# A change to a kernel

A Trainium2 kernel in Tile. Each change is traced through the code before it is run; then its result is given, and at the end why.

## The inputs

From the reference program:

~~~python
D_MODEL = 1024
BATCH = 1
SEQ = 128
DEPTH = 1
DEC_BATCH = 1
DEC_SEQ = 512
PAST_LEN = 128
GRID_W = 64
EPS = 1e-6
CONV_W = 3
N_BRANCH = 4
D_A = 256
H_B = 4
DK_B = 64
DV_B = 64
DQK_B = H_B * DK_B
D_B = H_B * DV_B
HGRN_CHUNK = 32
H_C = 4
HD_C = 64
D_C = H_C * HD_C
NA_ROWS = 8
NA_COLS = 16
NA_QCB = NA_COLS
NA_KCB = 2 * NA_COLS
G_D = 4
D_D = 256
CHUNK_D = 128
D_FF = 2816
IN_SIZES = (D_A, D_A, D_A, DQK_B, DQK_B, DQK_B, D_B, D_B, D_C, D_C, D_C, D_D, D_D)
W_IN = sum(IN_SIZES)
IN_SPLITS = tuple(int(s) for s in np.cumsum(IN_SIZES)[:-1])
kernel_name = 'hybrid_gated_mixers_diffusion_step'
_drawn_inputs = setup_inputs
def setup_inputs(seed: int = 0) -> dict:
    key = jax.random.key(seed)
    ks = jax.random.split(key, 32)
    f32 = jnp.float32
    D = D_MODEL
    def nrm(i, shape, scale):
        return jax.random.normal(ks[i], shape, f32) * scale
    return {
        'x_prompt': nrm(0, (BATCH, SEQ, D), 1.0),
        'x_sample': nrm(1, (DEC_BATCH, DEC_SEQ, D), 1.0),
        'cache_k': nrm(2, (DEC_BATCH, DEPTH, H_C, PAST_LEN, HD_C), 1.0),
        'cache_v': nrm(3, (DEC_BATCH, DEPTH, H_C, PAST_LEN, HD_C), 1.0),
        'state_hgrn': nrm(4, (DEC_BATCH, DEPTH, 2, H_B, DK_B, DV_B), 0.5),
        'c': nrm(5, (DEC_BATCH, D), 1.0),
        'c_ctx': nrm(6, (D,), 1.0),
        'norm1_g': 1.0 + nrm(7, (DEPTH, D), 0.05),
        'norm2_g': 1.0 + nrm(8, (DEPTH, D), 0.05),
        'w_ada': nrm(9, (DEPTH, D, 6 * D), 0.5 * D ** -0.5),
        'b_ada': nrm(10, (DEPTH, 6 * D), 0.01),
        'w_in': nrm(11, (DEPTH, D, W_IN), D ** -0.5),
        'conv_a_w': nrm(12, (DEPTH, CONV_W, D_A), CONV_W ** -0.5),
        'conv_a_b': nrm(13, (DEPTH, D_A), 0.01),
        'hgrn_lb': nrm(14, (DEPTH, 2, DQK_B), 0.5),
        'hgrn_norm_g': 1.0 + nrm(15, (DEPTH, D_B), 0.05),
        'na_rpb': nrm(16, (DEPTH, H_C, 2 * NA_ROWS - 1, 2 * NA_COLS - 1), 0.1),
        'gmlp_norm_g': 1.0 + nrm(17, (DEPTH, D_D), 0.05),
        'gmlp_ws': nrm(18, (DEPTH, G_D, CHUNK_D, CHUNK_D), CHUNK_D ** -0.5),
        'gmlp_b': 1.0 + nrm(19, (DEPTH, G_D, CHUNK_D), 0.05),
        'w_br_a': nrm(20, (DEPTH, D_A, D), D_A ** -0.5),
        'w_br_b': nrm(21, (DEPTH, D_B, D), D_B ** -0.5),
        'w_br_c': nrm(22, (DEPTH, D_C, D), D_C ** -0.5),
        'w_br_d': nrm(23, (DEPTH, D_D, D), D_D ** -0.5),
        'w_gate': nrm(24, (DEPTH, D, N_BRANCH * D), D ** -0.5),
        'b_gate': nrm(25, (DEPTH, N_BRANCH * D), 0.01),
        'w_o': nrm(26, (DEPTH, D, D), D ** -0.5),
        'w_up': nrm(27, (DEPTH, D, 2 * D_FF), D ** -0.5),
        'ffn_conv_w': nrm(28, (DEPTH, CONV_W, 2 * D_FF), CONV_W ** -0.5),
        'ffn_conv_b': nrm(29, (DEPTH, 2 * D_FF), 0.01),
        'w_down': nrm(30, (DEPTH, D_FF, D), D_FF ** -0.5),
        'final_norm_g': 1.0 + nrm(31, (D,), 0.05),
    }
def setup_inputs(seed=0):
    import zlib
    import numpy as np
    out = dict(_drawn_inputs(seed))
    spreads = {}
    factors = {'cache_k': 5.01,
     'cache_v': 4.28,
     'state_hgrn': 8.0,
     'norm2_g': 3.999,
     'b_ada': 3.288,
     'conv_a_b': 47.643,
     'hgrn_norm_g': 8.0,
     'na_rpb': 64.0,
     'gmlp_norm_g': 6.602,
     'gmlp_b': 6.509,
     'b_gate': 8.0,
     'ffn_conv_b': 8.0}
    for name, (base, spread) in spreads.items():
        noise = np.random.default_rng([zlib.crc32(name.encode()), seed]).standard_normal(out[name].shape)
        drawn = base * np.exp(spread * noise) if base else spread * noise
        out[name] = __import__('jax').numpy.asarray(drawn.astype(out[name].dtype))
    for name, factor in factors.items():
        out[name] = (out[name] * factor).astype(out[name].dtype)
    return out
~~~

## The kernel

This version passes the check below. Parts that the changes do not touch are left out, as marked.

~~~python
from contextlib import ExitStack
import numpy as np
import concourse.bass as bass
import concourse.tile as tile
from concourse import mybir
from concourse._compat import with_exitstack
F32 = mybir.dt.float32
F32R = mybir.dt.float32r
U8 = mybir.dt.uint8
AF = mybir.ActivationFunctionType
ALU = mybir.AluOpType
AX = mybir.AxisListType
P = 128
HD = [4, 5, 2.1, 7, 2.2, 1.4, 1.5, 5, 2.0, 2, 11]
NPAIR = 22
# ... lines 16 to 22 left out
wl0b xa1 AT2 Q01 rd2 Q02 xb1 m12 m02 ha1 xa2 P10 hb1 A3 xb2 lo1 lb3 P20 ha2 hb2 Q10 P11 lo2 ad3 P12
wh1b AT3 wh2b wl1b Q20 A4 rd3 wl2b P21 m13 ad4 m03 P22 xa3 AT4 A5 xb3 ha3 rd4 hb3 P30 m14 ad5 m04
Q11 lo3 xa4 AT5 Q12 P31 rd5 xb4 ha4 A6 m15 m05 hb4 xa5 lo4 P40 ad6 P32 xb5 ha5 A7 hb5 lo5 Q21 Q22
ad7 AT6 AT7 rd6 P41 rd7 m16 P42 m17 m06 m07 xa6 Q30 Q31 Q32 xa7 ha6 P50 P51 xb6 ha7 xb7 hb6 P52 hb7
# ... lines 27 to 32 stand in the diff
D = 1024
EPS = 1e-6
DFF = 2816
NFF = DFF // P
# ... lines 37 to 44 left out
def tile_step(ctx: ExitStack, tc: tile.TileContext, a: dict, outs: list, dbg=None):
    nc = tc.nc
    *o_y, o_ck, o_cv, o_st = outs
    PSUM = bass.MemoryType.PSUM
    const = ctx.enter_context(tc.tile_pool(name="const", bufs=1))
    big = ctx.enter_context(tc.tile_pool(name="big", bufs=1))
    wp = ctx.enter_context(tc.tile_pool(name="wp", bufs=3))
    rp = ctx.enter_context(tc.tile_pool(name="rp", bufs=3))
    gp = ctx.enter_context(tc.tile_pool(name="gp", bufs=4))
    dram = ctx.enter_context(tc.tile_pool(name="dram", bufs=1, space=bass.MemoryType.DRAM))
# ... lines 55 to 62 left out
    def step(j):
        try:
            j[0] = now[0] + (next(j[1]) or 0.0) * j[2]
# ... lines 66 to 76 left out
    def start(gen, delay=0.0, slack=1.0):
        jobs.append([now[0] + delay, gen, slack])
# ... lines 79 to 87 left out
    def nm(s):
        cnt[0] += 1
        return f"{s}_{cnt[0]}"
    def region(tag, shape, dt=F32):
        return big.tile(shape, dt, tag=tag, name=nm(tag))
    def pm():
        return psm.tile([P, 512], F32, tag="m", name=nm("m"))
# ... lines 95 to 106 left out
    ten, vec, pool, act, mm = nc.tensor, nc.vector, nc.gpsimd, nc.scalar.activation, nc.tensor.matmul
    ovec, opool, oact = Ordered(nc.vector), Ordered(nc.gpsimd), Ordered(nc.scalar).activation
    def dump(name, ap):
        if dbg is not None and name in dbg:
# ... lines 111 to 114 left out
    ones = const.tile([P, 32], F32, name="ones")
# ... lines 116 to 122 left out
    neghalf = const.tile([P, 20], F32, name="neghalf")
# ... lines 124 to 143 left out
    def modulate(f, x, eng=vec):
# ... lines 145 to 150 left out
    def ada_cols(fs, tag, homes, gap):
# ... lines 152 to 166 left out
        for f in fs:
            load(f + (1 if tag is not None else 2))
            raw = raws.pop(f)
            junk = gp.tile([P, D], mybir.dt.bfloat16, tag="gt", name=nm("junk"))
# ... lines 171 to 202 left out
    def feat(src, kt=8):
        raw = rp.tile([P, kt, P], F32, tag="raw", name=nm("raw"))
# ... lines 205 to 217 left out
    def rows(src, nk, nc_, tag=None, dma=False):
        raw = rp.tile([P, nk, nc_], F32, tag="raw", name=nm("raw"))
# ... lines 220 to 235 left out
    def gemm_half(o, c, w, k0, ks, kt, rh, rl, ticks=True):
# ... lines 237 to 251 left out
    R = {}
# ... lines 253 to 256 left out
    def evac_in(sec, n, ps):
# ... lines 258 to 283 left out
        elif sec in ("ac", "ax", "ab"):
# ... lines 285 to 298 left out
        elif sec in ("ck", "cq", "cv"):
            if sec == "cv":
                dst = need("G", "CG", [P, 1280])[:, n * T:(n + 1) * T]
            else:
                f = need("F", "CF", [P, 2560])
                o = 0 if sec == "ck" else 1280
                dst = f[:, o + n * T:o + (n + 1) * T]
# ... lines 306 to 308 left out
            for (b, r0, r1) in ((0, 0, 5), (1, 5, 8)):
                src = ps[:, b, 0:(r1 - r0) * 64].rearrange("p (r g c) -> p r g c", g=cg, c=cw)
                act(dv[:, r0:r1], src, AF.Copy, scale=sc)
            act(dst[:, TS:T], ps[:, 1, 192:320], AF.Copy, scale=sc)
    def hgrn():
# ... lines 314 to 356 left out
        for l in range(7):
# ... lines 358 to 365 left out
            W = 64 if l == 6 else 32
            ns = 320 // W
            for s0, par in ([(s_, r) for s_ in range(0, 10, ns) for r in range(2)] if l else ()):
                b = slice(64 * par, 64 * par + 64)
                m = pm()
                for i in range(s0, s0 + ns):
                    for g in range(P // W):
                        d, t0 = (0, W * g) if l < 5 else (1 - g % 2, W * (g ^ 1))
                        t0 += (i % 5) * P
                        k0 = i * P + W * g
# ... lines 376 to 503 left out
    def gmlp():
        du = R["DX0"][:, 0:1280]
        x1 = R["DX1"]
        vg, yt = x1[:, 0:1280], x1[:, 1280:2560]
# ... lines 508 to 547 left out
    def attn():
# ... lines 549 to 638 left out
        def s1(u):
            pr, n, _ = units_[u]
# ... lines 641 to 677 left out
        def s3(u):
            pr, n, _ = units_[u]
# ... lines 680 to 725 left out
    def tok_tile(sec, kh, w):
        if kh == 0:
            g0, g1 = pg(), pg()
            R[sec + "_ps"] = [g0[:, 0, :], g0[:, 1, :], g1[:, 0, :], g1[:, 1, :], pm()]
            if sec == "i":
                dst = need("E", "HE", [P, 2560])[:, 1280:2560]
            else:
                dst = region("X1", [P, 2560])
                R["DX1"] = dst
            R[sec + "_dst"] = dst
        dst = R[sec + "_dst"]
        for t in range(5):
            o = R[sec + "_ps"][t][:, 0:256]
            for k in range(4):
                ts = slice(t * P, (t + 1) * P)
                kx = kh * 4 + k
                for i, (x, h) in enumerate(((xhk, 0), (xlk, 0), (xhk, 1))):
                    mm(o, x(kx)[:, ts], w[:, h, k, :], start=(kx == 0 and i == 0), stop=(kx == 7 and i == 2))
                tick(0.33)
            if kh == 1:
                v = dst[:, t * 256:(t + 1) * 256]
                act(v, o, AF.Copy)
                if sec == "dv":
                    act(dst[:, 1280 + t * 256:1280 + (t + 1) * 256], v, AF.Square,
# ... lines 750 to 761 left out
    hdr = dram.tile([2, P, 4, T], F32, name="hdr")
# ... lines 763 to 766 left out
    ycd = dram.tile([P, 2, 2, T], F32, name="ycd")
    merged = []
    MHT = ["C", "A", "B", "D"]
    mh = {}
    def gate_tile(bi, n, w):
# ... lines 772 to 776 left out
        gt = gp.tile([P, T], F32, tag="gt", name=nm("gt"))
        gc = C_BG + GI[br] * 8 + n
        act(c2(gt), ps[:, :, 0:HC], AF.Sigmoid, bias=p1[:, gc:gc + 1])
        if n == 0:
# ... lines 781 to 786 stand in the diff
        pb = pg()
        gemm(pb, w, 8, 2, lambda k: y[:, 0, k, :], lambda k: y[:, 1, k, :])
        mg = merged[n // 4][:, n % 4, :]
        pbv = pb[:, :, 0:HC]
        if bi == 0:
            vec.tensor_tensor(c2(mg), pbv, c2(gt), ALU.mult)
        else:
            vec.tensor_tensor(c2(gt), pbv, c2(gt), ALU.mult)
            vec.tensor_tensor(mg, mg, gt, ALU.add)
    for bi in range(4):
        for n in range(8):
# ... lines 798 to 800 left out
            def ld_(bi=bi, n=n, br=br):
                return feat(a["w_gate"][GI[br] * 8 + n], 10)
            def cp(w, bi=bi, n=n):
# ... lines 804 to 809 stand in the diff
        nc.sync.dma_start(ycd, R["yc"].bitcast(F32))
        f = [region(t, [P, 2, 4, HC]) for t in "CB"]
        for c in range(2):
            for h in range(2):
                nc.sync.dma_start(f[c][:, h], hdr[h][:, :, c * HC:(c + 1) * HC])
# ... lines 815 to 820 stand in the diff
        for i, h, c in ((1, 0, 0), (2, 1, 0), (4, 1, 1), (3, 0, 1)):
            cs = slice(c * HC, (c + 1) * HC)
            gx["x"][i] = xh[:, 4 * h:4 * h + 4, cs], xl[h][:, :, cs]
        gx["t3"] = a12
        vec.tensor_tensor(a22, a21, a22, ALU.subtract)
        yield 1.5
        vec.tensor_tensor(a21, a11, a21, ALU.subtract)
        yield 1.5
        vec.tensor_tensor(a11, a22, a11, ALU.subtract)
        yield 1.5
        vec.tensor_tensor(a12, a12, a11, ALU.add)
        yield 1.5
        for i, x in ((6, a11), (5, a22), (7, a21)):
# ... lines 834 to 836 left out
    def g_split(i, x):
        h, l = gx["x"][i]
        act(h, x, AF.Copy)
        vec.tensor_tensor(l, x, h.bitcast(F32), ALU.subtract)
    def gp_id(p_):
        return PAIRS[p_]
    def gp_load(p_):
        bi, n = gp_id(p_)
        r = [rp.tile([P, 10, P], F32, tag="raw", name=nm("raw"))]
        r.append(region("G", [P, 10, P]) if p_ % 2 == 0 else rp.tile([P, 10, P], F32, tag="raw", name=nm("raw")))
# ... lines 847 to 849 left out
    def gunit(p_, i):
        if p_ % 2 == 0:
            return wp.tile([P, 5, 4, P], F32R, tag="w", name=nm("w"))
# ... lines 853 to 855 left out
    def low(w, x, h):
        ovec.tensor_tensor(w, x, h.bitcast(F32), ALU.subtract)
# ... lines 858 to 913 left out
    def g_merge(p_, i, pb):
        bi, n = gp_id(p_)
        n += 4 * i
        gt = gw[p_, "gt", i]
# ... lines 918 to 923 left out
        oact(o, x, AF.Sigmoid, bias=p1[:, gc:gc + 1])
# ... lines 925 to 929 left out
            ga = gw[p_, "gt", 0] = gp.tile([P, T], F32, tag="gt", name=nm("ga"))
            gb = gw[p_, "gt", 1] = gp.tile([P, T], F32, tag="gt", name=nm("gb"))
# ... lines 932 to 979 left out
        for p_ in range(GPAIR + 1):
# ... lines 981 to 996 left out
    x2t = []
    wo = {}
    st2 = const.tile([P, 4, 4], F32, name="st2")
    axs = [None]
    x2d = dram.tile([2, P, 4, T], F32, name="x2d")
# ... lines 1002 to 1005 left out
    def x2s(n, c):
        return x2t[n // 4][:, n % 4, c * HC:(c + 1) * HC]
    def add_out(ps, n, c, g, eng=None):
        x = x2s(n, c)
        for (t0, t1, v) in pieces(c):
            (eng or vec).scalar_tensor_tensor(x[:, t0:t1], ps[:, t0:t1], gcol[:, g, v, n % 8:n % 8 + 1], x[:, t0:t1],
                                              ALU.mult, ALU.add)
    def square(n, c, first, later=None):
        ax = axs[0]
        if first:
            oact(ax[:, c], x2s(n, c), AF.Square, scale=1.0 / 32)
            return
        q = gp.tile([P, HC], F32, tag="gt", name=nm("q"))
        oact(q, x2s(n, c), AF.Square, scale=1.0 / 32)
        add = lambda: ovec.tensor_tensor(ax[:, c], ax[:, c], q, ALU.add)
        if later is None:
            add()
        else:
            later.append(add)
    def stats_a(c, m):
        for j, t in enumerate((0, P, HC - P)):
            mm(m[:, 2 * j:2 * j + 2], axs[0][:, c, t:t + P], ones[:, 0:2], start=True, stop=True)
        pe(0.5)
    def stats_s(c, m):
        s = st2[:, c, 0:3]
        ovec.tensor_scalar(s, m[:, 0:6].rearrange("p (j v) -> p j v", v=2)[:, :, 0], EPS, None, ALU.add)
        opool.tensor_tensor(s, s, neghalf[:, 0:3], ALU.pow)
        return s
    def stats_d(c):
        dg = gp.tile([P, 3, P], F32, tag="gt", name=nm("dg"))
        ovec.tensor_tensor(dg, ident.unsqueeze(1).to_broadcast([P, 3, P]),
                           st2[:, c, 0:3].unsqueeze(2).to_broadcast([P, 3, P]), ALU.mult)
        return dg
# ... lines 1039 to 1041 left out
    def stats_c(dg, m):
        for j, (t, w) in enumerate(((0, P), (P, P), (2 * P, HC - 2 * P))):
            mm(m[:, t:t + w], onesf, dg[:, j, P - w:P], start=True, stop=True)
        pe(0.6)
# ... lines 1046 to 1067 left out
    def wo_mm(o, w, c, ks, first, last):
        for k in ks:
            for i, (hw, hx) in enumerate(((0, 0), (0, 1), (1, 0))):
                mm(o, w[:, hw, k, :], mh[k // 2][:, hx, k % 2, c * HC:(c + 1) * HC],
                   start=(first and k == ks[0] and i == 0), stop=(last and k == ks[-1] and i == 2))
            tick(0.44)
    def wo_end(o, n, c):
        add_out(o, n, c, 0)
        square(n, c, n == 0)
# ... lines 1077 to 1080 left out
    def wo_tile(n, w):
        if n == 0:
            start(up_early(), UE[2])
            axs[0] = region("G", [P, 2, HC])
            x2t.extend([region("E", [P, 4, T]), region("X0", [P, 4, T])])
            for i in range(2):
                pool.dma_start(x2t[i], a["x_t"][:, 4 * i:4 * i + 4])
# ... lines 1088 to 1101 left out
        if n == HOLD - 1:
# ... lines 1103 to 1106 left out
            nc.sync.dma_start(x2d[0], x2t[0])
# ... lines 1108 to 1111 left out
        nc.sync.dma_start(x2d[1][:, :, 0:HC], x2t[1][:, :, 0:HC])
        xw = hh["w"] = region("XH", [P, 4, 4, HC], F32R)
        sm, rb = pm(), pm()
        o = pm()[:, 0:HC]
        wo_mm(o, wo[5], 1, KO[0], True, False)
        stats_a(0, sm)
        dg = stats_b(0, sm)
# ... lines 1119 to 1123 left out
        stats_c(dg, rb)
        for q in range(2):
            normed(0, q, rb)
# ... lines 1127 to 1129 left out
        wo_end(o, 6, 1)
        scaled(6, 1)
        wo_full(7, 1, w)
        scaled(7, 1)
# ... lines 1134 to 1140 stand in the diff
        r = []
        for h in range(2):
            if h == 1 and p_ % 2 == 1 and p_ > 1:
                r.append(region("G", [P, 2, 4, P]))
            else:
                r.append(rp.tile([P, 2, 4, P], F32, tag="raw", name=nm("raw")))
            nc.sync.dma_start(r[h], a["w_up"][p_, h])
        return r
    def unit(p_, i):
        tag = None if p_ % 2 else ("MG1" if p_ == 0 else "MG0", "E", "C")[i]
        if tag is None:
            return wp.tile([P, 5, 4, P], F32R, tag="w", name=nm("w"))
        return region(tag, [P, 5, 4, P], F32R)
    def up_ah(p_, raw):
        w = up[p_, "A"] = unit(p_, 0)
        oact(w[:, 0:2], raw, AF.Copy)
    def low_dma(w, x):
        oact(w, x, AF.Copy, scale=-1.0)
        opool.dma_start(w, x, accum_op=ALU.add)
    def up_al(p_, raw):
        w = up[p_, "A"]
        ovec.tensor_tensor(w[:, 2:4], raw, w[:, 0:2].bitcast(F32), ALU.subtract)
# ... lines 1163 to 1166 left out
    upd = dram.tile([4, P, 5, 4, P], F32, name="upd")
    def up_early():
# ... lines 1169 to 1171 left out
        rb = region("H", [P, 8, P])
        for r, p_, h in ((r2, 2, 0), (r3, 3, 0), (ra, 0, 0), (rb, 0, 1), (r1, 1, 0)):
# ... lines 1174 to 1181 left out
        for p_, r, tag in ((0, ra, "MG1"), (1, r1, "S0")):
            w = up[p_, "A"] = region(tag, [P, 4, 4, P], F32R)
# ... lines 1184 to 1186 left out
        b11, b21, b22, b12 = ra[:, 0:4], ra[:, 4:8], rb[:, 0:4], rb[:, 4:8]
# ... lines 1188 to 1198 left out
        for i, v in enumerate((q[3], b22)):
# ... lines 1200 to 1203 left out
        up[p_, u] = w
# ... lines 1205 to 1230 left out
    def prod(o, p_, i, first, part=None):
# ... lines 1232 to 1245 left out
    def up_start(p_):
        if p_ == 2 or p_ == 3:
            up[p_, "b"] = [pm()[:, 0:HC], None]
        else:
            g = pg()
            up[p_, "b"] = [g[:, 0, 0:HC], g[:, 1, 0:HC]]
        if p_ >= BRIDGE:
            prod(up[p_, "b"][0], p_, 1, True)
            first_copy(p_)
        b3 = up[p_, "b3"] = pm()[:, 0:HC]
        if p_ >= BRIDGE:
            prod(b3, p_, 2, True)
        else:
            for part in range(2):
                prod(up[p_, "b"][0], p_, 1, True, part)
# ... lines 1261 to 1265 left out
    def first_copy(p_):
        s1 = up[p_, "s1"] = gp.tile([P, HC], F32, tag="gt", name=nm("s1"))
        oact(s1, up[p_, "b"][0], AF.Copy)
    def first_sum(p_):
        ovec.tensor_tensor(ubuf(p_, 0)[:, 1:1 + HC], up[p_, "b3"], up[p_, "s1"], ALU.add)
    UW = 642
    def ubuf(p_, i):
        key = ("MG1", "X0")[i] + "u"
        if key not in fx:
            fx[key] = region(key[:-1], [P, 2560])
            for j in range(4):
                z = fx[key][:, UW * j:UW * j + 1]
                opool.memset(z, 0.0)
                if j < 3:
                    opool.memset(fx[key][:, UW * j + TS + 1:UW * j + TS + 2], 0.0)
# ... lines 1281 to 1292 left out
    def centre(p_, i):
        n = p_ + 22 * i
        z = up[p_, "z", i] = xz()[:, 641 * (zc[0] % 3):641 * (zc[0] % 3) + 641]
        zc[0] += 1
        oact(z, ubuf(p_, i)[:, 1:642], AF.Identity, scale=p2[:, 44 + n:45 + n], bias=p2[:, 132 + n:133 + n])
    def taps(p_, i):
        n = p_ + 22 * i
        u, z = ubuf(p_, i), up[p_, "z", i]
        ovec.scalar_tensor_tensor(z, u[:, 0:641], p2[:, n:n + 1], z, ALU.mult, ALU.add)
        ovec.scalar_tensor_tensor(z, u[:, 2:643], p2[:, 88 + n:89 + n], z, ALU.mult, ALU.add)
    def gate(p_):
        oact(up[p_, "z", 1], up[p_, "z", 1], AF.Silu)
    def gated(p_):
# ... lines 1306 to 1312 stand in the diff
            up[p_, "b"][1] = pm()[:, 0:HC]
        b1 = up[p_, "b"][0]
        prod(b1, p_, 6, False)
        oact(tmp(p_ % 2), b1, AF.Copy)
    def up_pair(p_, r):
        n, q, o = p_ + 1, p_ - 1, p_ - 2
        inner, nx = p_ < NPAIR, n < NPAIR
        if p_ == 0:
            prod(up[p_, "b"][1], p_, 5, True)
# ... lines 1322 to 1325 left out
        if q >= 0:
            oact(tmp(2), up[q, "b"][0], AF.Copy)
            for (i0, i1, c) in S2:
                ovec.tensor_tensor(ubuf(q, 1)[:, c:c + i1 - i0], up[q, "b"][1][:, i0:i1], tmp(2)[:, i0:i1],
                                  ALU.subtract)
# ... lines 1331 to 1346 left out
        if inner:
            if p_ + 2 < NPAIR:
                r[p_ + 2] = up_load(p_ + 2)
            elif p_ + 2 == NPAIR:
# ... lines 1351 to 1354 left out
        if q >= 0:
            c1 = up[q, "b"][0]
# ... lines 1357 to 1366 left out
        if q >= 0:
            prod(up[q, "b"][1], q, 3, False)
            ovec.tensor_tensor(ubuf(q, 1)[:, 1:1 + HC], up[q, "b"][1], tmp(q % 2), ALU.subtract)
# ... lines 1370 to 1386 left out
    def operands():
        t = region("X0", [P, 2, 4, HC])
        t5, t6 = t[:, 0], t[:, 1]
        a11, a12, a21, a22 = [hh[c][:, q] for c in range(2) for q in range(2)]
        x4, x6, x5, x7 = [region(t_, [P, 2, 4, HC], F32R) for t_ in ("XL0", "A", "B", "D")]
        fx["x"].update({i: (x[:, 0], x[:, 1]) for i, x in ((6, x6), (5, x5), (7, x7), (4, x4))})
        def lo(x, v):
            ovec.tensor_tensor(x[:, 1], v, x[:, 0].bitcast(F32), ALU.subtract)
        ovec.tensor_tensor(t5, a21, a22, ALU.subtract)
        oact(x5[:, 0], t5, AF.Copy)
        ovec.tensor_tensor(t6, t5, a11, ALU.subtract)
        oact(x6[:, 0], t6, AF.Copy)
        lo(x5, t5)
        ovec.tensor_tensor(a21, a11, a21, ALU.subtract)
        oact(x7[:, 0], a21, AF.Copy)
        lo(x6, t6)
        oact(x4[:, 0], a22, AF.Copy)
        lo(x7, a21)
        ovec.tensor_tensor(t5, a12, t6, ALU.add)
        lo(x4, a22)
# ... lines 1407 to 1410 left out
    def up_all(_):
# ... lines 1412 to 1420 left out
        for p_ in range(2):
            up[p_, "b"] = [g[p_][:, c, 0:HC] for c in range(2)]
        dg = None
        for p_ in range(BRIDGE):
            if p_ > 1:
                up[p_, "b"] = [pm()[:, 0:HC], None]
            b3 = up[p_, "b3"] = pm()[:, 0:HC]
            prod(up[p_, "b"][0], p_, 1, True)
            if p_ < BRIDGE - 1:
                first_copy(p_)
            if p_ == 0:
                stats_a(1, g[0][:, 1])
                dg = stats_b(1, g[0][:, 1])
            if p_ == 1:
                stats_c(dg, g[1][:, 1])
# ... lines 1436 to 1445 left out
        for p_ in range(NPAIR + 1):
            up_pair(p_, r)
        taps(NPAIR - 1, 1)
        gate(NPAIR - 1)
        gated(NPAIR - 1)
        keep(NPAIR - 1)
        fixed[0] = False
# ... lines 1453 to 1465 stand in the diff
        i = 12 * o + k
        tag = RG[i // 8]
        if tag not in dn:
            dn[tag] = region(tag, [P, 8, HC])
        return dn[tag][:, i % 8:i % 8 + n]
# ... lines 1471 to 1481 stand in the diff
            k1 = min(11, k + 8 - (12 * o + k) % 8)
            back(o, h, c, k, k1, eng)
            k = k1
    def chain(g):
        tag, n, at = (("S0", 4, 2 * g), ("S0", 4, 2 * g), ("H", 2, 0), ("F", 5, 0), ("F", 5, 2), ("F", 5, 4))[g]
# ... lines 1487 to 1502 stand in the diff
            dn["r" + tag] = region(tag, [P, 4 if tag == "XH" else 2, 2, 2, HC], F32R)
        return dn["r" + tag][:, j]
# ... lines 1505 to 1535 stand in the diff
            low_dma(flat2(s[:, 1, 0:n]), flat2(x))
        else:
            ovec.tensor_tensor(s[:, 1, 0:n], x, s[:, 0, 0:n].bitcast(F32), ALU.subtract)
    def down_start(part_):
        if part_ == 0:
            for i in range(3):
                load_group(i)
        else:
            backs(0, 0, 0)
            for i in range(3, 6):
                load_group(i)
            backs(1, 0, 1)
            prep_w(0)
            prep_x(0)
    def group_mm(o, i, js):
        p_, g = GR[i]
        w, s = slots["w", i], slots["x", i]
        for kk in range(many(g)):
            k = 2 * g + kk
# ... lines 1555 to 1592 stand in the diff
        g2 = [gg[j // 2][:, j % 2] for j in range(4)]
# ... lines 1594 to 1668 stand in the diff
    UP = len(units) - 2
    def ahead(i):
        for j in range(i, min(i + DMA_AHEAD + 1, len(units))):
            if j > i and j >= UP or i <= GATES < j:
# ... lines 1673 to 1683 left out
    pool.memset(nap, float(np.e))
    oten, osp = Ordered(nc.tensor), Ordered(nc.sync)
    fs = {}
    def half(i, p_):
        return fs["raw", i][:, 4 * p_:4 * p_ + 4], fs["w", i][:, :, 4 * p_:4 * p_ + 4]
    def load(x):
# ... lines 1690 to 1692 left out
        elif x[0] in "pc":
            osp.dma_start(*((p1, a["p1"]) if x == "p" else (cst, a["cst"])))
        elif x[0] == "a":
            fs["ada", i] = region(("A", "B", "C", "D", "E", "S0", "A", "B")[i], [P, 8, 256])
            osp.dma_start(fs["ada", i], a["w_ada"][i])
        else:
            if x[2] == "a":
                fs["raw", i] = rp.tile([P, 8, P], F32, tag="raw", name=nm("raw"))
                fs["w", i] = wp.tile([P, 2, 8, P], F32R, tag="w", name=nm("w"))
            p_ = "ab".index(x[2])
            osp.dma_start(half(i, p_)[0], a["w_in"][OFF[SECTIONS[i // 2]] // P + i % 2][:, 4 * p_:4 * p_ + 4])
    def norm_op(x, i):
        m = st1[:, i:i + 1]
        if x == "sq":
            junk = gp.tile([P, D], mybir.dt.bfloat16, tag="gt", name=nm("junk"))
            oact(junk, xt[i], AF.Square, scale=1.0 / 32, accum_out=m)
        elif x == "pw":
            opool.tensor_scalar(m, m, EPS, None, ALU.add)
            opool.tensor_tensor(m, m, neghalf[:, 0:1], ALU.pow)
        else:
            ovec.tensor_scalar(xt[i], xt[i], m, 0.0, ALU.mult, ALU.add)
    def turn_op(x, i, h):
# ... lines 1715 to 1721 left out
        else:
            dst, src = xT[h][:, :, i * P:(i + 1) * P], m.rearrange("p (k c) -> p k c", k=4)
            if h == 0:
                oact(dst, src, AF.Copy)
            else:
                ovec.tensor_copy(dst, src)
    def weight_op(x, i, p_):
        raw, w = half(i, p_)
# ... lines 1730 to 1765 left out
    def product_op(x, k, i):
        if "o" not in fs:
            g0, g1, m0, m1 = pg(), pg(), pm(), pm()
# ... lines 1769 to 1776 left out
    def bound_op(i):
        c = p1[:, C_LB:C_LB + 4]
        if i == 0:
            ovec.tensor_tensor(lbx, c, c, ALU.subtract)
        elif i == 1:
            opool.tensor_tensor(lbe, nap, lbx, ALU.pow)
        elif i == 2:
            ovec.reciprocal(lb, lbe)
            ovec.tensor_tensor(lbe, lbe, lb, ALU.mult)
            ovec.tensor_tensor(lb, lbe, lbe, ALU.subtract)
# ... lines 1787 to 1792 left out
    for x in FIRST.split():
# ... lines 1794 to 1797 left out
        elif x == "ba":
            ovec.tensor_scalar(bada1, p1[:, C_BADA:C_BADA + 48], 1.0, None, ALU.add)
        elif x[:2] in ("sq", "pw", "sc"):
            norm_op(x[:2], n[0])
        elif x[:2] == "ev" or x[0] == "T":
            turn_op(*(("ev", *n) if x[0] == "e" else ("T", int(x[1]), int(x[2]))))
        elif x[0] == "w":
            weight_op(x[:2], *n)
        elif x[:2] in ("ad", "AT", "rd", "m0", "m1"):
            ada_op(x[:2], n[0])
        elif x[0] == "A":
            ada_op("A", int(x[1]))
        elif x[:2] == "lb":
            bound_op(n[0])
        elif x[0] in "PQ":
# ... lines 1813 to 1818 left out
    p2 = const.tile([P, 184], F32, name="p2t")
    nc.sync.dma_start(p2, a["p2"])
# ... lines 1821 to 1835 left out
        if i < 1:
            rd[4 + i] = units[4 + i][1](ld[4 + i])
    for i in range(3, len(units)):
# ... lines 1839 to 1845 stand in the diff
    arr = {}
    for k in ["x_prompt", "x_sample", "cache_v", "state_hgrn", "b_ada", "gmlp_b"]:
        arr[k] = f(k)
    def tiles(w, k, c):
        return np.ascontiguousarray(w.reshape(k, P, -1, c).transpose(2, 1, 0, 3))
    w_in = f("w_in")[0]
    arr["w_in"] = tiles(w_in, 8, P)
    arr["w_tok"] = np.stack([tiles(w_in[:, OFF[s]:OFF[s] + 256], 8, 256)[0].reshape(P, 2, 4, 256)
                             .transpose(1, 0, 2, 3) for s in ("i", "dv")])
    br = np.concatenate([f("w_br_" + b)[0] for b in "abcd"], 1)
    arr["w_gate"] = tiles(np.concatenate([f("w_gate")[0], br], 0), 10, P)
    w = arr["w_gate"].reshape(4, 2, 4, P, 10, P)
    arr["w_gp"] = np.ascontiguousarray(
        np.stack([w[:, 0], w[:, 1][..., [4, 5, 6, 7, 0, 1, 2, 3, 8, 9], :]], 2)).reshape(16, 2, P, 10, P)
    w = tiles(f("w_up")[0], 8, P).reshape(2, NFF, P, 2, 4, P)
    arr["w_up"] = np.ascontiguousarray(np.stack([w[0], w[1, :, :, ::-1]], 1))
    w = f("w_ada")[0]
    arr["w_ada"] = tiles(np.concatenate([w[:, :D].reshape(D, 8, 1, P), w[:, D:2 * D].reshape(D, 8, 1, P)], 2)
                         .reshape(D, 2 * D), 8, 256)
    arr["w_adt"] = np.ascontiguousarray(w[:, 2 * D:].T.reshape(32, P, D))
    arr["cc"] = np.concatenate([f(k).reshape(1, -1) for k in ("c", "c_ctx")], 0)
    arr["w_o"] = tiles(f("w_o")[0], 8, P)
    arr["w_down"] = np.ascontiguousarray(f("w_down")[0].reshape(2, 11, P, 2, 512).transpose(0, 3, 2, 1, 4))
    x = np.concatenate([f("x_sample")[0], f("x_prompt")[0]], 0)
    arr["x_t"] = np.ascontiguousarray(x.T.reshape(8, P, T).transpose(1, 0, 2))
    rows = [f(k).reshape(-1, P) for k in ["c", "c_ctx", "b_ada", "norm1_g", "norm2_g", "conv_a_w",
                                          "conv_a_b", "hgrn_lb", "hgrn_norm_g", "gmlp_norm_g", "b_gate"]]
    arr["p1"] = np.ascontiguousarray(np.concatenate(rows, 0).T)
    rows = [f(k).reshape(-1, P) for k in ("ffn_conv_w", "ffn_conv_b", "final_norm_g")]
    arr["p2"] = np.ascontiguousarray(np.concatenate(rows, 0).T)
    arr["gmlp_ws"] = np.ascontiguousarray(f("gmlp_ws")[0].transpose(2, 0, 1).reshape(P, 512))
    arr["cache_k"] = np.ascontiguousarray(f("cache_k")[0, 0].reshape(2, 2, P, 64).transpose(1, 3, 0, 2)
                                          .reshape(P, 256))
    rpb = f("na_rpb")[0]
    pad = np.zeros((4, 15, 64), rpb.dtype)
    pad[:, :, 16:47] = rpb
    r, c = np.arange(8), np.arange(16)
    mgi, ji, ci = np.arange(6), np.arange(8), np.arange(8)
# ... lines 1884 to 1886 left out
    row, col = np.broadcast_arrays(row, col)
    arr["rpbe"] = np.ascontiguousarray(pad[:, row, col].reshape(4, P, 384))
    amask = np.zeros((P, 3, 4, 8, 8), np.float32)
# ... lines 1890 to 1895 left out
    arr["amask"] = amask.reshape(P, 768)
    s, t = np.arange(P)[:, None] % 32, np.arange(32)[None, :]
    lm = np.zeros((P, 5, 32), np.float32)
# ... lines 1899 to 1902 left out
    arr["cst"] = np.concatenate([np.eye(P), s == t], 1).astype(np.float32)
    return arr
def build(arrays, dbg_shapes=None):
    import concourse.bacc as _bacc
    nc = _bacc.Bacc("TRN2", target_bir_lowering=False, num_devices=1, dynamic_dma_scratch_size=4096)
    args = {k: nc.dram_tensor(f"in_{k}_dram", v.shape, mybir.dt.from_np(v.dtype), kind="ExternalInput").ap()
            for k, v in arrays.items()}
    outs = [nc.dram_tensor(f"out_{i}_dram", s, mybir.dt.from_np(np.dtype(d)), kind="ExternalOutput").ap()
            for i, (s, d) in enumerate(_OUTS)]
# ... lines 1912 to 1916 left out
    return nc
def kernel(**inputs):
    from concourse.bass_utils import run_bass_kernel_spmd as _run
# ... lines 1920 to 1925 stand in the diff
~~~

## The check

Each version is built for the chip and then run in the instruction-level simulator with its race detector on. The run must end, and the outputs must be finite and agree with the reference within bounds. A version can fail by a data race, a semaphore race, a deadlock, NaN or inf, wrong values, a read of memory that it has not written, or a refusal by the build. The simulator fills memory that was never written with NaN and refuses most reads of bytes that still belong to an earlier tile. Tile gives a tile its slot at its first write; tiles of one tag take their slots in the order in which the code first writes them, while other ready work may be reordered; a deadlock over slots is found when the kernel is built.

## Change 1, to the kernel above

~~~diff
--- before.py
+++ after.py
@@ -27,6 +27,7 @@
 Q40 lo6 Q41 P60 lo7 P61 Q60 Q42 Q50 P62 P70 Q51 Q70 P71 Q52 Q61 Q71 P72 Q62 Q72
 """
 UE = [3, 2.4, 6]
+WS = 7
 T = 640
 TS = 512
 HC = 320
@@ -781,6 +782,7 @@
             drain(lambda: "y" + br in R and "hgrn_done" in R)
         if (bi, n) == (0, 4):
             drain(lambda: "ada47" in R)
+            start(weight_sums(), 10)
         if bi == 0 and n % 4 == 0:
             merged.append(region("MG%d" % (n // 4), [P, 4, T]))
         y = R["y" + br]
@@ -804,6 +806,19 @@
                 gate_tile(bi, n, w)
             plain(ld_, cp)
     gx, gw = {}, {}
+    wsum = dram.tile([4, P, 11, 512], F32, name="wsum")
+    def weight_sums():
+        for k0, k1 in ((0, 4), (4, 8), (8, 11)):
+            for dst, src, acc in ((0, (0, 0), 0), (3, (0, 1), 0), (0, (0, 1), 1), (3, (1, 1), 1), (1, 0, 0),
+                                  (1, (1, 1), 1), (2, 1, 0), (2, (1, 0), 1)):
+                x = wsum[src] if isinstance(src, int) else a["w_down"][src[0], src[1]]
+                o, x = [v[:, k0:k1].rearrange("p a b -> p (a b)") for v in (wsum[dst], x)]
+                if acc:
+                    pool.dma_start(o, x, accum_op=ALU.add)
+                else:
+                    pool.dma_start(o, x)
+                yield WS
+        R["wsum"] = True
     def g_operands():
         while "yc" not in R:
             yield 1
@@ -815,6 +830,7 @@
         yield 8
         while "ada47" not in R:
             yield 1
+        yield 10
         (a11, a12), (a21, a22) = [[x[:, h] for h in range(2)] for x in f]
         ops = {i: region(t, [P, 2, 4, HC], F32R) for i, t in ((6, "X0"), (5, "X1"), (7, "F"))}
         gx["x"] = {i: (x[:, 0], x[:, 1]) for i, x in ops.items()}
@@ -1134,7 +1150,7 @@
         nc.sync.dma_start(x2d[1][:, :, HC:T], x2t[1][:, :, HC:T])
     for n in range(8):
         plain(lambda n=n: feat(a["w_o"][n]), lambda w, n=n: wo_tile(n, w))
-    actd = dram.tile([NPAIR, P, T + 1], F32, name="actd")
+    actd = dram.tile([NPAIR, P, T], F32, name="actd")
     fx = {}
     up = {}
     def up_load(p_):
@@ -1306,7 +1322,8 @@
         za, zg = up[p_, "z", 0], up[p_, "z", 1]
         ovec.tensor_tensor(zg, zg, za, ALU.mult)
     def keep(p_):
-        opool.dma_start(actd[p_], up[p_, "z", 1])
+        opool.dma_start(actd[p_][:, 0:TS], up[p_, "z", 1][:, 0:TS])
+        opool.dma_start(actd[p_][:, TS:T], up[p_, "z", 1][:, TS + 1:T + 1])
     S2 = ((0, 192, 321), (192, HC, 514))
     def up_u2(p_):
         if up[p_, "b"][1] is None:
@@ -1453,13 +1470,13 @@
     units.append((lambda: None, lambda pr: None, up_all))
     dn, slots = {}, {}
     RG = ["E", "C", "MG0", "A", "B", "D"]
-    ORDER = (1, 5, 6, 4, 7, 2, 3)
-    CHAIN = {1: (0, 1), 5: (1, 1), 6: (1, 0)}
+    ORDER = (1, 5, 6, 3, 7, 2, 4)
+    BLOCK = {1: (0, 0), 2: (1, 0), 3: (1, 1)}
+    WSUM = {5: 0, 6: 1, 4: 2, 7: 3}
+    STARTS = (1, 5, 2)
     GR = [(p_, g) for p_ in ORDER for g in range(6)]
-    FIRST_BANKS = (1, 6, 7, 3)
-    X_DMA = [(p_, g) for p_, gs in ((5, range(2, 6)), (6, (1, 3, 5)), (7, (1, 3)), (2, range(6)), (3, range(6)))
-             for g in gs]
-    chained = []
+    FIRST_BANKS = (1, 6, 7, 4)
+    X_DMA = [(p_, g) for p_, gs in ((5, range(2, 6)), (6, (1, 3, 5)), (3, (1, 3, 5))) for g in gs]
     def many(g):
         return 1 if g == 5 else 2
     def atile(o, k, n):
@@ -1471,11 +1488,7 @@
     def back(o, h, c, k0, k1, eng):
         dst = atile(o, k0, k1 - k0)
         src = actd[11 * h + k0:11 * h + k1].rearrange("n p t -> p n t")
-        if c == 0:
-            eng.dma_start(dst, src[:, :, 0:HC])
-        else:
-            eng.dma_start(dst[:, :, 0:TS - HC], src[:, :, HC:TS])
-            eng.dma_start(dst[:, :, TS - HC:HC], src[:, :, TS + 1:T + 1])
+        eng.dma_start(dst, src[:, :, c * HC:(c + 1) * HC])
     def backs(o, h, c, eng=nc.sync):
         k = 0
         while k < 11:
@@ -1487,16 +1500,13 @@
         if "w" + tag not in dn:
             dn["w" + tag] = region(tag, [P, n, 512])
         return dn["w" + tag][:, at:at + many(g)]
-    def wblock(b, g):
-        return a["w_down"][b[0], b[1]][:, 2 * g:2 * g + many(g)]
+    def wblock(p_, g):
+        w = a["w_down"][BLOCK[p_][0], BLOCK[p_][1]] if p_ in BLOCK else wsum[WSUM[p_]]
+        return w[:, 2 * g:2 * g + many(g)]
     flat2 = lambda x: x.rearrange("p a b -> p (a b)")
     def load_group(i):
         p_, g = GR[i]
-        if p_ == 1:
-            nc.sync.dma_start(chain(g), wblock((0, 0), g))
-        elif p_ in (2, 3):
-            r = slots["raw", i] = rp.tile([P, 2, 512], F32, tag="raw", name=nm("raw"))[:, 0:many(g)]
-            nc.sync.dma_start(r, wblock((1, 0) if p_ == 2 else (1, 1), g))
+        nc.sync.dma_start(chain(g), wblock(p_, g))
     def ring(i):
         tag, j = (("XH", i % 8), ("XL%d" % (i % 8 // 2 - 2), i % 2))[i % 8 > 3]
         if "r" + tag not in dn:
@@ -1505,31 +1515,25 @@
     def prep_w(i):
         p_, g = GR[i]
         n = many(g)
-        wr = slots.pop(("raw", i)) if p_ in (2, 3) else chain(g)
         w = slots["w", i] = wp.tile([P, 2, 2, 512], F32R, tag="w", name=nm("w"))
-        oact(w[:, 0, 0:n], wr, AF.Copy)
-        ovec.tensor_tensor(w[:, 1, 0:n], wr, w[:, 0, 0:n].bitcast(F32), ALU.subtract)
-        if p_ in CHAIN:
-            opool.dma_start(flat2(wr), flat2(wblock(CHAIN[p_], g)), accum_op=ALU.add)
-        elif p_ == 4:
-            nc.sync.dma_start(wr, wblock((0, 1), g))
-            chained.append(lambda: opool.dma_start(flat2(wr), flat2(wblock((1, 1), g)), accum_op=ALU.add))
+        oact(w[:, 0, 0:n], chain(g), AF.Copy)
+        ovec.tensor_tensor(w[:, 1, 0:n], chain(g), w[:, 0, 0:n].bitcast(F32), ALU.subtract)
+        if i + 6 < len(GR):
+            load_group(i + 6)
     def prep_x(i):
         p_, g = GR[i]
         n, k = many(g), 2 * g
         a11, a21, a22, a12 = [atile(o, k, n) for o in range(4)] if p_ != 1 else [atile(0, k, n)] * 4
-        x = {1: a11, 4: a22, 7: a21, 2: a12, 3: a12}.get(p_)
+        x = {1: a11, 6: a22, 7: a21, 2: a12, 4: a11}.get(p_)
         if x is None:
             x = gp.tile([P, 2, HC], F32, tag="gt", name=nm("x"))[:, 0:n]
         if p_ == 5:
             ovec.tensor_tensor(x, a21, a22, ALU.subtract)
             ovec.tensor_tensor(a21, a11, a21, ALU.subtract)
         elif p_ == 6:
-            ovec.scalar_tensor_tensor(x, a21, -1.0, a22, ALU.mult, ALU.subtract)
-        elif p_ == 7:
-            ovec.tensor_tensor(a22, a22, a21, ALU.add)
+            ovec.scalar_tensor_tensor(a22, a21, -1.0, a22, ALU.mult, ALU.subtract)
         elif p_ == 3:
-            ovec.tensor_tensor(a12, a12, a22, ALU.subtract)
+            ovec.tensor_tensor(x, a12, a22, ALU.add)
         s = slots["x", i] = ring(i)
         oact(s[:, 0, 0:n], x, AF.Copy)
         if GR[i] in X_DMA:
@@ -1555,38 +1559,36 @@
             for j in js:
                 for q, (h, x) in enumerate(((0, 0), (0, 1), (1, 0))):
                     mm(o[j], w[:, h, kk, j * P:(j + 1) * P], s[:, x, kk, :],
-                       start=(p_ in (1, 5, 4, 2, 3) and k == 0 and q == 0), stop=(k == 10 and q == 2),
+                       start=(p_ in STARTS and k == 0 and q == 0), stop=(k == 10 and q == 2),
                        skip_group_check=True)
                 tick(0.44)
-    ENDS = {1: ((0, 0, 1),), 5: ((4, 0, 1), (4, 1, 1)), 6: ((4, 0, 2),), 4: ((0, 1, 1),),
-            7: ((4, 1, 2), (0, 1, 1)), 2: ((0, 0, 1),), 3: ((4, 0, 1),)}
+    ENDS = {1: (0, 0, 1), 5: (4, 1, 1), 6: (4, 0, 2), 3: (4, 0, 1), 7: (4, 1, 2), 2: (0, 0, 1), 4: (0, 1, 1)}
     def ended(p_, j, o):
-        for n, c, g in ENDS[p_]:
-            add_out(o[j], j + n, c, g)
-            if p_ in (7, 2, 3):
-                square(j + n, c, (p_, n, j) in ((7, 4, 0), (2, 0, 0)), adds)
+        n, c, g = ENDS[p_]
+        add_out(o[j], j + n, c, g)
+        if p_ in (3, 7, 2):
+            square(j + n, c, j == 0 and p_ != 2, adds)
     adds = []
     def add_up():
         while adds:
             adds.pop(0)()
     def down_end_f(rb):
         for n in range(8):
-            x = x2s(n, 1)
+            x = x2s(n, 0)
             ovec.scalar_tensor_tensor(x, x, p2[:, 176 + n:177 + n], rb[:, 0:HC], ALU.mult, ALU.mult)
             if n % 2 == 1:
-                nc.sync.dma_start(o_y[1][:, n - 1:n + 1], x2t[n // 4][:, n % 4 - 1:n % 4 + 1, HC:T])
+                nc.sync.dma_start(o_y[0][:, n - 1:n + 1], x2t[n // 4][:, n % 4 - 1:n % 4 + 1, 0:HC])
             yield
     def gained(n, to=None):
-        ovec.tensor_scalar(x2s(n, 0) if to is None else to, x2s(n, 0), p2[:, 176 + n:177 + n], None, ALU.mult)
+        oact(x2s(n, 1) if to is None else to, x2s(n, 1), AF.Copy, scale=p2[:, 176 + n:177 + n])
     TP = ((0, P), (P, P), (2 * P, HC - 2 * P))
     def turned(n, banks, x=None):
-        x = x2s(n, 0) if x is None else x
+        x = x2s(n, 1) if x is None else x
         for (t, w), m in zip(TP, banks):
             ten.transpose(m[0:w, n % 4 * P:(n % 4 + 1) * P], x[:, t:t + w], ident)
         pe(0.33)
     def down_all(_):
         x2t[:] = [region("X0", [P, 4, T]), region("X1", [P, 4, T])]
-        backs(2, 1, 1)
         axs[0] = region("G", [P, 2, HC])
         g1 = [pm(), pm(), pm(), pm()]
         gg = [pg(), pg()]
@@ -1594,75 +1596,79 @@
         fixed[0] = True
         late, tail, px = [], [], 3
         for i, (p_, g) in enumerate(GR):
-            if 5 < i + 4 < len(GR):
-                load_group(i + 4)
-            if i in (4, 9):
-                opool.dma_start(x2t[i // 9], x2d[i // 9])
-            if i == 12:
-                backs(3, 1, 0, opool)
             if 0 < i < len(GR) - 2:
                 prep_w(i + 2)
+            if i in (3, 6):
+                nc.sync.dma_start(x2t[i // 6], x2d[i // 6])
+            if i == 8:
+                backs(3, 1, 0)
+            if i == 24:
+                backs(0, 1, 1)
             for _ in range(2):
                 if px <= min(i + (2 if i < 3 else 3 if i < 6 else 4), len(GR) - 1):
                     prep_x(px)
                     px += 1
-            if chained and GR[i + 1][1] != 0:
-                chained.pop(0)()
             o = [m[:, 0:HC] for m in (g1 if p_ in FIRST_BANKS else g2)]
             if i >= len(GR) - 2:
                 continue
             group_mm(o, i, range(4))
             add_up()
-            for _ in range(2 if p_ == 2 and g == 1 else 1):
+            for _ in range(2 if p_ == 4 and g == 1 else 1):
                 if late and (p_ != 5 or g > 1):
                     late.pop(0)()
-            for _ in range(2):
+            for _ in range(4):
                 next(tail[0], None) if tail else None
             if g == 5:
                 late += [lambda p_=p_, j=j, o=o: ended(p_, j, o) for j in range(4)]
-            if p_ == 2 and g == 3:
-                stats_a(1, g1[0])
-                stats_s(1, g1[0])
-            if p_ == 2 and g == 4:
-                dg = stats_d(1)
-            if p_ == 2 and g == 5:
-                stats_c(dg, g1[1])
-                rb = gp.tile([P, HC], F32, tag="gt", name=nm("rb"))
-                oact(rb, g1[1][:, 0:HC], AF.Copy)
-                tail.append(down_end_f(rb))
-            if p_ == 3 and g == 3:
-                for n in range(4):
+            if p_ == 4 and g == 1:
+                for n in range(4, 8):
                     gained(n)
-        for _ in tail[0]:
-            pass
+            if p_ == 4 and g == 2:
+                add_up()
+                stats_a(0, g2[0])
+                stats_s(0, g2[0])
+            if p_ == 4 and g == 3:
+                stats_c(stats_d(0), g2[1])
+                tail.append(down_end_f(g2[1]))
         for j in range(4):
+            if j == 3:
+                for n in range(4, 7):
+                    turned(n, [g2[0], g2[2], g2[3]])
             for i in range(len(GR) - 2, len(GR)):
                 group_mm(o, i, (j,))
+            if j < 2:
+                for _ in range(2):
+                    next(tail[0], None)
+            add_out(o[j], j, 1, 1)
             add_up()
-            add_out(o[j], j + 4, 0, 1)
+            q = gp.tile([P, HC], F32, tag="gt", name=nm("q"))
+            oact(q, x2s(j, 1), AF.Square, scale=1.0 / 32)
             if j < 3:
-                square(j + 4, 0, False, adds)
-                gained(j + 4)
-            else:
-                q = gp.tile([P, HC], F32, tag="gt", name=nm("q"))
-                oact(q, x2s(7, 0), AF.Square, scale=1.0 / 32)
+                adds.append(lambda q=q: ovec.tensor_tensor(axs[0][:, 1], axs[0][:, 1], q, ALU.add))
+                gained(j)
+        turned(7, [g2[0], g2[2], g2[3]])
+        for n in range(3):
+            turned(n, g1)
+        m = g2[1]
+        for k, x in enumerate((axs[0][:, 1], q)):
+            if k:
                 last = gp.tile([P, HC], F32, tag="gt", name=nm("last"))
-                gained(7, last)
-                for n in range(4):
-                    turned(n, g2)
-                for n in range(4, 7):
-                    turned(n, g1)
-        m = g2[3]
+                gained(3, last)
+            for j, (t, w) in enumerate(TP):
+                c = 6 * k + 2 * j
+                mm(m[0:w, c:c + 2], x[:, t:t + w], ones[:, 0:2], start=True, stop=True)
+        turned(3, g1, last)
+        s = st2[:, 1, 0:3]
+        v = m[:, 0:12].rearrange("p (k j v) -> p k j v", k=2, j=3)[:, :, :, 0]
+        ovec.tensor_scalar(st2[:, 2, 0:3], v[:, 0], EPS, None, ALU.add)
+        ovec.tensor_tensor(s, v[:, 1], st2[:, 2, 0:3], ALU.add)
+        opool.tensor_tensor(s, s, neghalf[:, 0:3], ALU.pow)
         for j, (t, w) in enumerate(TP):
-            for k, x in enumerate((axs[0][:, 0], q)):
-                mm(m[0:w, 2 * j:2 * j + 2], x[:, t:t + w], ones[:, 0:2], start=(k == 0), stop=(k == 1))
-        turned(7, g1, last)
-        s = stats_s(0, m)
-        for j, (t, w) in enumerate(TP):
-            oact(x2t[0][0:w, j, 0:512], g2[j][0:w, :], AF.Copy, scale=s[0:w, j:j + 1])
-            ovec.tensor_scalar(x2t[1][0:w, j, 0:512], g1[j][0:w, :], s[0:w, j:j + 1], None, ALU.mult)
-            for h in range(2):
-                nc.sync.dma_start(o_y[0][t:t + w, h * 512:(h + 1) * 512], x2t[h][0:w, j, 0:512])
+            y = x2t[0][:].rearrange("p a b -> p (a b)")[:, j * D:(j + 1) * D] if j < 2 else \
+                x2t[1][:].rearrange("p a b -> p (a b)")[:, 0:D]
+            oact(y[0:w, 0:512], g1[j][0:w, :], AF.Copy, scale=s[0:w, j:j + 1])
+            ovec.tensor_scalar(y[0:w, 512:D], (g2[0], g2[2], g2[3])[j][0:w, :], s[0:w, j:j + 1], None, ALU.mult)
+            nc.sync.dma_start(o_y[1][t:t + w], y[0:w])
         fixed[0] = False
     units.append((lambda: None, lambda pr: None, down_all))
     DMA_AHEAD, PREP_AHEAD = 4, 2
@@ -1839,7 +1845,7 @@
         ahead(i)
         units[i][2](rd[i])
         rd[i] = ld[i] = None
-_OUTS = [((320, 1024), "float32"), ((128, 8, 320), "float32"), ((1, 1, 4, 128, 64), "float32"),
+_OUTS = [((128, 8, 320), "float32"), ((320, 1024), "float32"), ((1, 1, 4, 128, 64), "float32"),
          ((1, 1, 4, 128, 64), "float32"), ((1, 1, 2, 4, 64, 64), "float32")]
 def host_arrays(inputs):
     f = lambda k: np.ascontiguousarray(inputs[k])
@@ -1920,6 +1926,6 @@
     arrays = host_arrays(inputs)
     nc = build(arrays)
     r = _run(nc, [{f"in_{k}_dram": v for k, v in arrays.items()}], core_ids=[0]).results[0]
-    y, yt, *rest = [r[f"out_{i}_dram"] for i in range(len(_OUTS))]
-    y = np.concatenate([y, yt.transpose(2, 1, 0).reshape(HC, D)], 0)
+    yt, y, *rest = [r[f"out_{i}_dram"] for i in range(len(_OUTS))]
+    y = np.concatenate([yt.transpose(2, 1, 0).reshape(HC, D), y], 0)
     return (np.ascontiguousarray(y[TS:])[None], np.ascontiguousarray(y[:TS])[None], *rest)
~~~

### Trace

1. Hunks in order.
- `WS = 7`: a pacing constant.
- `gate_tile`: at `(0, 4)` it starts the job `weight_sums()`.
- New DRAM tile `wsum` [4, P, 11, 512] and its generator of plain and accumulating DMAs on `pool`.
- `g_operands`: an extra `yield 10`.
- `actd`: row width T + 1 becomes T. `keep` now stores in two pieces.
- Tables: `ORDER`, `BLOCK`, `WSUM`, `STARTS`, `FIRST_BANKS`, `X_DMA`. `chained` goes.
- `back`: a single DMA of `c * HC:(c + 1) * HC`.
- `wblock`, `load_group`, `prep_w`: every weight goes through `chain(g)` and is reloaded six groups ahead.
- `prep_x`: new operand formulas.
- `ENDS`, `ended`, `down_end_f`, `gained`, `turned`: the column halves are swapped.
- `down_all`: the line `backs(2, 1, 1)` is removed. The x2 loads move to sync at i = 3 and 6, `backs(3, 1, 0)` goes to i = 8, and `backs(0, 1, 1)` is added at i = 24. The tail is new.
- `_OUTS` and `kernel`: outputs 0 and 1 are swapped.

2. Weight sums. Write b11, b12, b21, b22 for blocks (0,0), (0,1), (1,0), (1,1). For each k range the eight steps give wsum0 = b11 + b12, wsum3 = b12 + b22, wsum1 = wsum0 + b22 and wsum2 = wsum1 + b21. The Trainium skill's DMA page says that a DMA reading what an earlier one wrote, or accumulating onto it, must wait on the earlier semaphore. All of these go through one DRAM tile, `wsum`, which Tile tracks, so it emits those waits. The ranges 0:4, 4:8 and 8:11 cover all 11. Both operands are float32 and the issuer is GpSimd, which is where an accumulating DMA must be issued.

3. Does the new product order still give the right matrix? Take a_cj as token half c and K half j.
- P1 = a11·b11, into g1.
- P5 = (a21 − a22)(b11 + b12), into g2 with start. After it `a21` holds a11 − a21.
- P6: `a22` becomes a21 − a11 − a22, with weight wsum1, onto g1.
- P3: x = a12 + a22', weight b22, onto g2.
- P7: a11 − a21 with wsum3, onto g1.
- P2: a12·b21, g2 started afresh.
- P4: tile 0 reloaded with the true a22, weight wsum2, onto g1.

With gain 2 read as the negated gain (its definition is left out), C12 = −(P1 + P6) + (P5 + P3) reduces to a11·b12 + a12·b22. C22 = P5 − (P1 + P6 + P7) reduces to a21·b12 + a22·b22. C21 = P1 + P6 + P7 + P4 reduces to a21·b11 + a22·b21. C11 = P1 + P2. The algebra is right, provided the tiles hold what their names say.

4. `actd` layout. `keep` writes 0:512 from z 0:512 and 512:640 from z 513:641. `back` reads 0:320 or 320:640, all of it written. The old form skipped the same gap column on the read side, so the shapes agree at [P, n, 320].

5. Who fills each activation tile before its first read?
- o = 0: `backs(0, 0, 0)` in `down_start(1)`, before `prep_x(0)`.
- o = 1: `backs(1, 0, 1)` in the same branch. Its indices 12..22 lie in "C" and "MG0".
- o = 3: `backs(3, 1, 0)` at i = 8. P3 begins at group 18, and the `prep_x` limit i + 4 reaches 18 at i = 14, after the load.
- o = 0 again: `backs(0, 1, 1)` at i = 24. The last reader of the old a11 is P5's `ovec.tensor_tensor(a21, a11, a21, ...)` in groups 6..11, prepared long before. P4 is first prepared near i = 32.
- o = 2: the old code had `backs(2, 1, 1)` just after the x2t regions, and the change deletes it. Is it issued elsewhere? `down_start` is printed whole and has only o = 0 and o = 1. The new `down_all` has only o = 3 and o = 0. No added line in any hunk names o = 2.

6. Follow o = 2 by hand. `atile(2, k, n)` has index 24 + k, so k = 0..7 is `RG[3]` = "A" at slots 0..7, and k = 8..10 is `RG[4]` = "B" at slots 0..2. The o = 3 load has indices 36..46, that is "B" slots 4..7 and "D" slots 0..6, so it never touches those bytes. At i = 3 the `px` limit is i + 3 = 6, so `prep_x(6)` runs with p_ = 5, g = 0. It executes `ovec.tensor_tensor(x, a21, a22, ALU.subtract)` with a22 = "A"[:, 0:2]. This `region("A", [P, 8, HC])` is a new tile under the tag that `operands()` used for x6, and nothing has written it. The first write to a22 is P6's, six groups later, and that instruction reads a22 too. So the read meets unwritten bytes or an earlier tile's bytes. It happens on every schedule, because no DMA is left for it to be ordered against.

7. Could a left-out line hold that load? Lines not in the diff are the same in both versions, so such a line would have made the removed one a duplicate. Nothing printed suggests one.

8. Chain reload. `load_group(i + 6)` writes `chain(g)` after `prep_w(i)` has read it twice, and i + 6 has the same g. Groups 0..5 are loaded in `down_start`, so six loads ahead covers all 42. Tile orders the write after those reads.

9. x2 loads. i = 3 gives `x2t[0]` and i = 6 gives `x2t[1]` (6 // 6 = 1). P1's ends start at i = 8, and P5's at i = 12. Both loads come first.

10. The tail generator. `len(GR)` is 42, and P4 has i = 36..41. `tail.append(down_end_f(...))` comes at g = 3, i = 39, after that trip's four `next` calls found `tail` empty. Trips 40 and 41 hit `continue`. The j loop then pulls two at j = 0 and two at j = 1, four in all. `down_end_f` yields once for each of 8 rows, so rows n = 4..7 are never scaled or stored, and the old drain `for _ in tail[0]` is gone. By the printed lines, `o_y[0][:, 4:8]` is left unwritten, a second fault met only at the end.

11. Statistics. Squares of half 0 come from P3 (first, j = 0) and P2, those of half 1 from P7 and the end loop. The last one, q, is summed separately in columns 6..11 of g2[1] and added through `st2[:, 2, 0:3]`, with only one PSUM input per instruction. The generator that reads g2[1] is abandoned by then, so those bytes are free.

12. Weighing. The weight sums, algebra and chain reloads hold. The deleted `backs(2, 1, 1)` leaves a22 unwritten at `prep_x(6)`, early in the down projection and on every schedule. The short tail would show only in the final output. The forecast is a refusal or NaN detection at that first read of an unwritten tile, which is a read of never-written memory.

Verdict before the run: it reads memory that it has not written, or goes out of bounds (chance of passing: 3 in 100).

### Result

The version read memory that it had not written, or went out of bounds.

~~~text
RuntimeError: Attempt to read data for sbuf tensor A_804_9616 (id: 543) accessed memory that's potentially conflicting with
  - A_618_6765 (line 93, id: 401)
~~~

## Trying a fix

Steps 5 and 6 found it: A_804_9616 is the a22 tile that `prep_x(6)` reads unwritten; A_618_6765 is an earlier "A" tile. Restore `backs(2, 1, 1)` at its former place, before that read. Step 10's short tail is mended by four `next` calls per early j.

~~~diff
--- before.py
+++ after.py
@@ -1590,4 +1590,5 @@
     def down_all(_):
         x2t[:] = [region("X0", [P, 4, T]), region("X1", [P, 4, T])]
+        backs(2, 1, 1)
         axs[0] = region("G", [P, 2, HC])
         g1 = [pm(), pm(), pm(), pm()]
@@ -1638,5 +1639,5 @@
                 group_mm(o, i, (j,))
             if j < 2:
-                for _ in range(2):
+                for _ in range(4):
                     next(tail[0], None)
             add_out(o[j], j, 1, 1)
~~~

The restored load writes k = 0..10 of a22 before P5 and P6 read them, with the new `actd` layout already handled by `back`. Eight `next` calls cover rows n = 0..7 before g2[1] is reused for the last statistics. No tile or byte is added. The remaining risk is a fault in the reordered tail or the weight-sum job that the early stop hid; the algebra and slot order argue for a pass. Chance of passing: 77 in 100.

The patched version passed the check.

The run confirms that the version passes with `backs(2, 1, 1)` restored and eight pulls on `down_end_f`; it was not run on a chip, and neither hunk was tested alone. The patch cures the fault. It gives up only the removal of that one load. The load could also stand later, ahead of `prep_x(6)` at i = 3, and the missing rows could be drained after the j loop, before `m = g2[1]` is written.

## Why change 1 failed

The check refuses most reads of bytes that still belong to an earlier tile. Before the change, `backs(2, 1, 1)` right after the x2t regions filled the tile of o = 2 before any operand was formed from it. By the code a chip would be harmed too: nothing loads a22, so P5, P6 and P3 would use stale bytes (not run).

Step 10's fault did not show in a run. Its rule is that a generator does only the work its pulls reach. The old `for _ in tail[0]` ran `down_end_f` to its end, whatever the earlier pulls had left.

The trace in hindsight. The forecast was right. Steps 5 and 6 decided it: listing each `backs` call against each tile, then running `px` to `prep_x(6)` at i = 3. Step 10's second fault recounts correctly: four pulls run rows 0..3, so `o_y[0][:, 4:8]` stays unstored.

Step 3's algebra could not be judged from the first result. The patched version leaves step 2's waits on `wsum` and step 3's algebra as the change wrote them and passes, which agrees with them as far as the check reaches, including step 3's reading of the left-out gain 2. Step 7 inferred that no left-out line loads o = 2, and the message agrees.

To carry over. When a change reorders loads into shared tags, list every operand tile with the call that fills it before its first read, and treat each removed load call as a fault until either a replacement is found or no read of what it loaded is left. When a draining loop over a generator is removed, count its remaining pulls against its rows.
